# A change to a kernel

A Trainium2 kernel in raw Bass. Each change is traced through the code before it is run; then its result is given, and at the end why.

## The inputs

From the reference program:

~~~python
D_MODEL = 1024
BATCH = 1
SEQ = 1024
DEPTH = 1
N_HEADS = 8
HEAD_DIM = 64
N_KV_HEADS = 2
GROUP = N_HEADS // N_KV_HEADS
ATTN_WIDTH = N_HEADS * HEAD_DIM
KV_WIDTH = 2 * N_KV_HEADS * HEAD_DIM
N_NSA_BRANCHES = 3
CMP_BLOCK = 32
CMP_STRIDE = 16
CMP_HIDDEN = 64
SEL_BLOCK = 64
SEL_TOP_N = 16
WINDOW = 512
Q_BLOCK = 128
POOL_GROUPS = 4
POOL_GROUP_DIM = 128
POOL_WIDTH = POOL_GROUPS * POOL_GROUP_DIM
POOL_WINDOWS = (2, 4, 8, 16)
N_MIXERS = 2
D_FF = 4 * D_MODEL
IN_WIDTH = ATTN_WIDTH + N_NSA_BRANCHES * KV_WIDTH + N_NSA_BRANCHES * N_HEADS + POOL_WIDTH + N_MIXERS * D_MODEL
EPS = 1e-6
NEG = -1e30
FORCE = 1e6
kernel_name = "nsa_pool_gated_hybrid"
_drawn_inputs = setup_inputs
def setup_inputs(seed: int = 0) -> dict:
    key = jax.random.key(seed)
    ks = jax.random.split(key, 16)
    def nrm(k, shape, fan_in):
        return jax.random.normal(k, shape, jnp.float32) * (fan_in ** -0.5)
    def gain(k, shape):
        return 1.0 + 0.02 * jax.random.normal(k, shape, jnp.float32)
    return {
        "x": jax.random.normal(ks[0], (BATCH, SEQ, D_MODEL), jnp.float32),
        "norm1_g": gain(ks[1], (DEPTH, D_MODEL)),
        "w_in": nrm(ks[2], (DEPTH, D_MODEL, IN_WIDTH), D_MODEL),
        "cmp_pe": 0.02 * jax.random.normal(ks[3], (DEPTH, 2, CMP_BLOCK, HEAD_DIM), jnp.float32),
        "cmp_w1": nrm(ks[4], (DEPTH, 2, CMP_BLOCK, HEAD_DIM, CMP_HIDDEN), CMP_BLOCK * HEAD_DIM),
        "cmp_w2": nrm(ks[5], (DEPTH, 2, CMP_HIDDEN, HEAD_DIM), CMP_HIDDEN),
        "w_attn_proj": nrm(ks[6], (DEPTH, ATTN_WIDTH, D_MODEL), ATTN_WIDTH),
        "w_pool": nrm(ks[7], (DEPTH, POOL_GROUPS, POOL_GROUP_DIM, POOL_GROUP_DIM), POOL_GROUP_DIM),
        "pool_scale": gain(ks[8], (DEPTH, POOL_WIDTH)),
        "w_pool_proj": nrm(ks[9], (DEPTH, POOL_WIDTH, D_MODEL), POOL_WIDTH),
        "w_out": nrm(ks[10], (DEPTH, D_MODEL, D_MODEL), D_MODEL),
        "norm2_g": gain(ks[11], (DEPTH, D_MODEL)),
        "w_ff1": nrm(ks[12], (DEPTH, D_MODEL, D_FF), D_MODEL),
        "w_ff2": nrm(ks[13], (DEPTH, D_FF, D_MODEL), D_FF),
        "final_g": gain(ks[14], (D_MODEL,)),
    }
def setup_inputs(seed=0):
    import zlib
    import numpy as np
    out = dict(_drawn_inputs(seed))
    spreads = {}
    factors = {'norm1_g': 4.742,
     'cmp_pe': 200.0,
     'pool_scale': 18.338,
     'norm2_g': 13.312,
     'final_g': 23.653}
    for name, (base, spread) in spreads.items():
        noise = np.random.default_rng([zlib.crc32(name.encode()), seed]).standard_normal(out[name].shape)
        drawn = base * np.exp(spread * noise) if base else spread * noise
        out[name] = __import__('jax').numpy.asarray(drawn.astype(out[name].dtype))
    for name, factor in factors.items():
        out[name] = (out[name] * factor).astype(out[name].dtype)
    return out
~~~

## The kernel

This version passes the check below. Parts that the changes do not touch are left out, as marked.

~~~python
import concourse.bass as bass
from concourse import mybir
from contextlib import ExitStack
def hybrid_trunk(nc, x, norm1_g, w_in, cmp_pe, cmp_w1, cmp_w2, w_attn_proj, w_pool, pool_scale,
                 w_pool_proj, w_out, norm2_g, w_ff1, w_ff2, final_g, out):
    f32 = mybir.dt.float32
    f32r = mybir.dt.float32r
    ALU = mybir.AluOpType
    ACT = mybir.ActivationFunctionType
    P = 128
    S, D = x.shape[1], x.shape[2]
    KT = D // P
    TT = S // P
    HALF = 512
    FF = w_ff1.shape[2]
    HEADS, HD, GROUPS = 8, 64, 2
    GR = HEADS // GROUPS
# ... lines 18 to 29 left out
    U_POOL, U_GATE, U_KC, U_VC, U_KS, U_VS, U_KW, U_VW, U_Q = 0, 4, 5, 6, 7, 8, 9, 10, 11
# ... lines 31 to 35 left out
    HK = KT // 2
# ... lines 37 to 42 left out
    ITEMS = SETS * N_PROD
    DONE_ROUND = RP * N_PROD + QUADS * 2 * N_PROD
# ... lines 45 to 51 stand in the diff
    w_ap_u = w_attn_proj[0].rearrange("(k p) n -> p k n", p=P)
    w_pp_u = w_pool_proj[0].rearrange("(k p) n -> p k n", p=P)
# ... lines 54 to 57 left out
    with ctx:
        def sem(name):
            return ctx.enter_context(nc.semaphore(name))
        START = (nc.sbuf_base + 63) // 64 * 64
        END = nc.sbuf_usable_end
        cursor = [START]
# ... lines 64 to 68 left out
        def place(name, shape, dt=f32):
            off = cursor[0]
            cursor[0] += size_of(shape)
            assert cursor[0] <= END, (name, cursor[0] - END)
# ... lines 73 to 86 stand in the diff
        rs = place("rs", [P, 2, GR, 3])
        kC = place("kC", [P, GROUPS, CP], f32r)
        cursor[0] = (cursor[0] + 4095) // 4096 * 4096
# ... lines 90 to 94 left out
        ARENA = cursor[0]
        assert ARENA % 4096 == 0
        kS = place("kS", [P, GROUPS, S], f32r)
        kW = place("kW", [P, GROUPS, S], f32r)
        vS = place("vS", [P, TT, GROUPS, 2 * HD], f32r)
        vW = place("vW", [P, TT, GROUPS, 2 * HD], f32r)
# ... lines 101 to 128 left out
        GATE_STAGE = cursor[0]
        zst = place("zst", [P, 2, HALF])
        TC = place("TC", [P, CP_STEP * (TT - 1) + CP])
        cursor[0] = REGION
        xt = place("xt", [P, TT, D])
        after_x = cursor[0]
        assert after_x <= QUERIES
        cursor[0] = QUERIES
# ... lines 137 to 139 left out
        chid = place("chid", [HD, 2, GROUPS, CP])
        chid2 = place("chid2", [HD, GROUPS, 2, CP])
# ... lines 142 to 148 stand in the diff
        tA = place("tA", [P, PAD + S])
        tB = place("tB", [P, PAD + S])
        icnt = place("icnt", [P, 4, PAD])
        wp = place("wp", [P, 4, P])
        gate_t = place("gate_t", [P, TT * NG])
        assert cursor[0] <= after_x
        cursor[0] = STAGE
# ... lines 156 to 166 left out
        cursor[0] = GATE_STAGE
        gtd = place("gtd", [GW, S])
        cursor[0] = ARENA
# ... lines 170 to 175 left out
        TAIL = cursor[0]
# ... lines 177 to 180 left out
        cursor[0] = max(RAW, QUERIES - size_of([P, 2, S]))
# ... lines 182 to 184 left out
        def at(name, shape, offset, dt=f32):
            assert offset + size_of(shape) <= END + 24, name
            return nc.alloc_sbuf_tensor_at(name, shape, dt, offset=offset)
        TILE = HALF * 4
# ... lines 189 to 213 left out
        for q in range(RP):
            for c, name in enumerate(("A11", "A12", "A22", "S1", "S2", "S3", "S4")):
                for part in range(2):
                    hid[name, q, part] = at(f"h{name}_{q}_{part}", [P, HALF], hid_homes[q][2 * c + part], f32r)
                if name in ("S1", "S2", "S3", "S4"):
                    hid_raw[name, q] = at(f"h{name}_{q}_raw", [P, HALF], hid_homes[q][2 * c + 1])
        sqa = at("sqa", [P, S], TAIL + 14 * TILE)
        inv2 = at("inv2", [P, S], TAIL + 14 * TILE)
        sqt = at("sqt", [P, HALF], TAIL + 16 * TILE)
        raw = [at(f"raw{c}", [P, HK, P], WRAW + TILE * ((2, 3, 0, 1)[c])) for c in range(4)]
        raw_dn = [at(f"raw_dn{c}", [P, HK, P], WRAW + (4096, 6144, 0, 2048)[c]) for c in range(4)]
        RING = 4
        ring_hi = [at(f"ring_hi{c}", [P, HK, P], WHI + TILE * ((2 + c) % RING), f32r) for c in range(RING)]
        ring_lo = [at(f"ring_lo{c}", [P, HK, P], WLO + TILE * ((2 + c) % RING), f32r) for c in range(RING)]
        b11, b12, b21, b22 = (raw[c][:] for c in range(4))
        source = {I_B11: b11, I_B21: b21, I_T2: t2[:], I_T1: b11, I_T3: b12, I_B22: b22, I_T4: t2[:]}
# ... lines 230 to 239 stand in the diff
        psX = ctx.enter_context(nc.psum_tensor("psX", [P, 4, HALF], f32))
        psS0 = psU[:, 0:2, :].rearrange("p b n -> p (b n)")
        psS1 = psU[:, 2:4, :].rearrange("p b n -> p (b n)")
        proj = nc.dram_tensor("proj_scratch", [N1 * P, S], f32).ap()
        oscr = nc.dram_tensor("attn_scratch", [HEADS * HD, S], f32).ap()
        zscr = nc.dram_tensor("gate_scratch", [2 * D, S], f32).ap()
        resid = nc.dram_tensor("residual_scratch", [D, S], f32).ap()
        x_in = [sem(f"x_in{t}") for t in range(TT)]
        const_in, gain_t, gain_ready = sem("const_in"), sem("gain_t"), sem("gain_ready")
# ... lines 249 to 280 left out
        res = [sem("res0"), sem("res1")]
# ... lines 282 to 284 left out
        sq_ready = sem("sq_ready")
        sq_sum, ms_done, root2, inv_ready = sem("sq_sum"), sem("ms_done"), sem("root2"), sem("inv_ready")
# ... lines 287 to 295 stand in the diff
        def proj_col(n):
            return O_POOL + P * n if n < U_GATE else O_GATE if n == U_GATE else O_GATE - 6 * P + P * (n - U_KC) if n < U_Q \
# ... lines 298 to 301 left out
        def chunk(it, r):
            b = blocks(ITER[it][1])
            lo, hi = [round(len(b) * c / GR) for c in (r, r + 1)]
            return [(first_block[it] + k, *b[k]) for k in range(lo, hi)]
# ... lines 306 to 359 left out
        def hid_count(p, name):
            return hid_counts(p)[0] + HID_LO.index(name) + 1 if p < PAIRS - RP else hid_counts(p)[0] + HID_NAME.index(name) + 1
# ... lines 362 to 367 left out
        def up_bank(p, which):
            q = p % RP
            return {"X": psU[:, 2 * (p // RP % 2) + q], "Y": psX[:, q], "Z": psX[:, 2 + q]}[which]
        def down_bank(r, d, which, e):
            return {"X": psU[:, 2 * ((r + 1 + d) % 2) + e], "Y": psX[:, e], "Z": psX[:, 2 + e]}[which]
        def down_place(d, c, e):
            m = 4 * d + 2 * (c in (1, 2)) + e
# ... lines 375 to 380 stand in the diff
        @block.sync
        def _(sp):
            def load(n, src, slot):
                sp.wait_ge(w_hi, n - 1)
                sp.wait_ge(w_lo, n - 1)
                sp.dma_start(wraw[:, slot], src).then_inc(w_raw[slot], 16)
            sp.dma_start(g1row[:], norm1_g).then_inc(g1_in, 16)
            for t in range(TT // 2):
                sp.dma_start(xt[:, t, :], x[0, t * P:(t + 1) * P, :]).then_inc(x_in[t], 16)
            sp.dma_start(wraw[:, 0], w_in_u[:, :, bass.ds(proj_col(0), P)]).then_inc(w_raw[0], 16)
# ... lines 391 to 398 stand in the diff
                    sp.dma_start(cw1[:, b, :, s], cmp_w1[0][b, s * CSTRIDE:(s + 1) * CSTRIDE].rearrange("(j l) d h -> (l d) j h", l=2)).then_inc(cw_in, 16)
            sp.dma_start(cw2[:, :, 0:HD], cmp_w2[0].rearrange("b h e -> h b e")).then_inc(cw_in, 16)
            sp.dma_start(cw2[:, :, HD:], cmp_w2[0].rearrange("b h e -> h b e")).then_inc(cw_in, 16)
            sp.dma_start(pet[:], cmp_pe[0].rearrange("b (j l) d -> j b (l d)", l=2)).then_inc(cw_in, 16)
            def load_unit(n):
                if n < N1:
                    load(n, w_in_u[:, :, bass.ds(proj_col(n), P)], n % 2)
                elif n < N3:
                    q = n - NZ
                    load(n, w_in_u[:, :, bass.ds(O_MERGE + (q % 2) * D + (q // 2) * P, P)], n % 2)
# ... lines 409 to 420 left out
            def load_shifted(dst, unit, s):
                src = rows(unit).rearrange("(g d) t -> d g t", d=HD)
                sp.dma_start(dst[0:HD], src).then_inc(s, 16)
                sp.dma_start(dst[HD:P, :, 0:S - 1], src[:, :, 1:S]).then_inc(s, 16)
            def load_twice(dst, unit, s):
                src = rows(unit).rearrange("(g d) t -> d g t", d=HD)
                for side in range(2):
                    sp.dma_start(dst[side * HD:(side + 1) * HD], src).then_inc(s, 16)
            def load_q(it):
# ... lines 430 to 432 left out
                src = proj[U_Q * P + g * GR * HD:U_Q * P + (g + 1) * GR * HD, i * P:(i + 1) * P]
# ... lines 434 to 535 left out
            def store_res(m):
                for h in range(2):
                    cols = slice(h * HALF, (h + 1) * HALF)
                    sp.wait_ge(res[h], m + 1)
                    sp.dma_start(resid[m * P:(m + 1) * P, cols], xT[:, m, cols]).then_inc(st_res, 16)
# ... lines 541 to 543 left out
            def load_set(n, c):
# ... lines 545 to 547 left out
                if k < RP:
                    src = w_ff1_u[:, HK * half:HK * (half + 1), (2 * p + side) * P:(2 * p + side + 1) * P]
                    dst = raw[c][:]
                else:
                    src = w_ff2_u[:, HK * r + half:HK * (r + 1):2, 4 * P * d + 2 * P * side:4 * P * d + 2 * P * (side + 1)]
                    dst = raw[c][:].rearrange("p (q e) n -> p q (e n)", q=RP)
                sp.dma_start(dst, src).then_inc(up_in[c], 16)
# ... lines 555 to 571 left out
                sp.wait_ge(w_lo, past + I_B22 + 1)
                load_set(n, 3)
# ... lines 574 to 581 stand in the diff
                    sp.wait_ge(added[b][e], 16 * QUADS * (ROUNDS - 1))
            for i in range(HALVES):
                m, cols = i % KT, slice(i // KT * HALF, (i // KT + 1) * HALF)
# ... lines 585 to 598 stand in the diff
            def link(ins):
                count[0] += 1
                ins.then_inc(chain_p, 1)
                pool.wait_ge(chain_p, count[0])
            link(pool.memset(ident[:], 0.0))
            link(pool.affine_select(out=ident[:], in_=ident[:], compare_op=ALU.not_equal, fill=1.0, base=0,
                                    pattern=[[-1, P]], channel_multiplier=1))
            pool.memset(epsb[:], EPS)
            pool.memset(ones[:], 1.0).then_inc(consts, 1)
# ... lines 608 to 631 left out
            pool.wait_ge(xt_ready, TT)
# ... lines 633 to 647 left out
            for m in range(HK):
                for h in range(2):
                    s = 2 * m + h
                    pool.wait_ge(res[h], m + 1)
                    xs = xT[:, m, h * HALF:(h + 1) * HALF]
                    if m == 0:
                        pool.tensor_tensor(sqa[:, h * HALF:(h + 1) * HALF], xs, xs, ALU.mult).then_inc(sq_sum, 1)
                    else:
                        link(pool.tensor_tensor(sqt[:], xs, xs, ALU.mult))
                        pool.wait_ge(sq_sum, s)
                        pool.tensor_tensor(sqa[:, h * HALF:(h + 1) * HALF], sqa[:, h * HALF:(h + 1) * HALF], sqt[:],
                                           ALU.add).then_inc(sq_sum, 1)
                        pool.wait_ge(sq_sum, s + 1)
            pool.wait_ge(st_res, 16 * HALVES)
            for r in range(ROUNDS - 1):
                for d in range(QUADS):
                    for c in range(4):
                        for e in range(2):
                            rows, cols = down_place(d, c, e)
# ... lines 667 to 671 left out
                            pool.dma_start(resid[rows, cols], sums[b][e][:], accum_op=ALU.add).then_inc(added[b][e], 16)
        @block.scalar
        def _(act):
            def split_hi(n, slot, raw_count, first=False, used=None):
# ... lines 676 to 678 left out
                nc.scalar.activation(whi[:, slot], wraw[:, slot], ACT.Copy).then_inc(w_hi, 1)
            def square(t):
# ... lines 681 to 685 left out
                nc.scalar.activation(sqj[:], xt[:, t, :], ACT.Square, accum_out=ssum[:, t:t + 1]).then_inc(ss_ready, 1)
            def root(t):
                act.wait_ge(ss_ready, t + 1)
                nc.scalar.activation(msq[:, t:t + 1], ssum[:, t:t + 1], ACT.Sqrt, scale=1.0 / D, bias=epsb[:]).then_inc(rms_ready, 1)
            def h_high(t):
                act.wait_ge(xt_ready, t + 1)
                for q in range(2):
                    nc.scalar.activation(ahi[:, 4 * q:4 * q + 4, t * P:(t + 1) * P],
                                         turn_bank(t, q).rearrange("p (k t) -> p k t", k=4), ACT.Copy).then_inc(h_hi, 1)
            act.wait_ge(consts, 1)
            nc.scalar.activation(sqj[:, 0:1], ones[:, 0:1], ACT.Sqrt).then_inc(root_table, 1)
# ... lines 697 to 718 left out
            def evac_proj(n, slot, col, reuse=None):
# ... lines 720 to 722 left out
                nc.scalar.activation(stage[:, slot, 0:HALF], psU[:, proj_bank(n, 0)], ACT.Copy, scale=qscale[:, col]).then_inc(ev[0], 1)
            act.wait_ge(consts, 2)
            act.wait_ge(xs_ready, TT)
            def late_half_of_bias():
                act.wait_ge(misc, M_BIAS)
                nc.scalar.activation(cbh[:], psX[HD:P, (M_BIAS - 1) % 4, 0:4], ACT.Copy).then_inc(half_b, 1)
            def late_half_of(b):
                s = (M_KHID, M_VHID)[b]
                act.wait_ge(misc, s)
                nc.scalar.activation(cz[:], psX[HD:P, (s - 1) % 4, 0:P], ACT.Copy).then_inc(half_b, 1)
# ... lines 733 to 773 left out
            def exponentials(it, r, k):
                g, i = ITER[it]
                lo, hi = branch_cols(i)[k]
                if k == 0:
                    act.wait_ge(nb_ready, it * GR + r + 1)
                nc.scalar.activation(PB[it % 2][:, r, lo:hi], PB[it % 2][:, r, lo:hi], ACT.Exp,
                                     scale=2.0 ** -(g * GR + r + 1), bias=nb[:, it % 2, r, k:k + 1],
                                     accum_out=esum[:, it % 2, r, k:k + 1]).then_inc(exp_done, 1)
# ... lines 782 to 834 left out
            def mixed(m, u):
                act.wait_ge(xr_t, m + 1)
                nc.scalar.activation(xT[:, 0:4, bass.ds(P * m, P)],
                                     psX[:, 2 * u].rearrange("p (k t) -> p k t", k=4), ACT.Copy).then_inc(xT_a, 1)
                for h in range(2):
                    act.wait_ge(c_sum, 2 * m + h + 1)
                    nc.scalar.activation(ahi[:, bass.ds(m, 1), h * HALF:(h + 1) * HALF], ct[:, h:h + 1], ACT.Copy,
                                         scale=0.5).then_inc(c_hi, 1)
# ... lines 843 to 847 left out
            def item_hi(g):
# ... lines 849 to 867 left out
                nc.scalar.activation(weights_of(g)[0], raw_of(g), ACT.Copy).then_inc(w_hi, 1)
            def op_high(name, j):
                dst = ops[name, j, 0][:]
                if name in ("S1", "S2", "S4"):
                    act.wait_ge(op_raw, RAW_ORDER.index((name, j)) + 1)
                    nc.scalar.activation(dst, raws[name, j][:], ACT.Copy).then_inc(op_hi, 1)
                elif name == "S3":
                    act.wait_ge(op_raw, RAW_ORDER.index((name, j)) + 1)
                    nc.scalar.activation(dst, raws[name, j][:], ACT.Copy, scale=g2[:, j:j + 1]).then_inc(op_hi, 1)
                else:
                    m, h = {"A11": (j, 0), "A12": (j + HK, 0), "A22": (j + HK, 1)}[name]
                    act.wait_ge(res[h], m + 1)
                    nc.scalar.activation(dst, xT[:, m, h * HALF:(h + 1) * HALF], ACT.Copy, scale=g2[:, m:m + 1]).then_inc(op_hi, 1)
            def pre_product(j):
                nc.scalar.activation(raws["S1", j][:], xT[:, j, HALF:], ACT.Copy, scale=g2[:, j:j + 1]).then_inc(pre_ready, 1)
            def square_x(m, h):
                act.wait_ge(sq_sum, 2 * m + h)
                nc.scalar.activation(sqt[:], xT[:, m, h * HALF:(h + 1) * HALF], ACT.Square).then_inc(sq_ready, 1)
            for m in range(KT):
# ... lines 887 to 893 left out
                if m < HK:
                    op_high("A11", j)
                    act.wait_ge(res[1], m + 1)
# ... lines 897 to 914 left out
            def copy_up(p, i):
# ... lines 916 to 920 left out
                nc.scalar.activation(sums[b][q][:], up_bank(p, which), ACT.Copy).then_inc(copied, 1)
            def copy_down(r, d, i, e):
# ... lines 923 to 929 left out
                nc.scalar.activation(sums[b][e][:], down_bank(r, d, which, e), ACT.Copy).then_inc(copied, 1)
            def hidden_hi(p, c):
                t = sums[SUM_TILE[c]][p % RP][:]
                act.wait_ge(relued, 4 * p + c + 1)
                nc.scalar.activation(t, t, ACT.Square).then_inc(squared, 1)
                if c < 3 or p >= PAIRS - RP:
                    if p == 1 and c == 0:
                        act.wait_ge(st_res, 16 * HALVES)
                    act.wait_ge(squared, 4 * p + c + 1)
                    nc.scalar.activation(hid[HID_NAME[c], p % RP, 0][:], t, ACT.Copy).then_inc(hid_hi, 1)
            def hidden_sums_hi(p, names):
                for name in names:
                    act.wait_ge(hid_sum, 4 * p + ("S1", "S2", "S4", "S3").index(name) + 1)
                    nc.scalar.activation(hid[name, p % RP, 0][:], hid_raw[name, p % RP][:], ACT.Copy).then_inc(hid_hi, 1)
            def root2_of():
                for h in range(2):
                    act.wait_ge(ms_done, 2)
                    nc.scalar.activation(inv2[:, h * HALF:(h + 1) * HALF], psU[:, 2 + h], ACT.Sqrt, scale=1.0 / D, bias=epsb[:]).then_inc(root2, 1)
            for r in range(ROUNDS):
                for k in range(SETS if r < ROUNDS - 1 else RP):
                    p, d = RP * r + k, k - RP
                    for i in range(N_PROD):
# ... lines 952 to 967 left out
                        if p == 0 and i == I_T4:
                            for c in (1, 2, 3):
# ... lines 970 to 994 stand in the diff
            def link(ins):
                count[0] += 1
# ... lines 997 to 1005 left out
            def normalize(t):
                dve.wait_ge(rms_ready, t + 1)
                nc.vector.reciprocal(msq[:, t:t + 1], msq[:, t:t + 1]).then_inc(rstd_ready, 1)
                dve.wait_ge(rstd_ready, t + 1)
                xs = xt[:, t, :].rearrange("p (h n) -> p h n", h=2)
                nc.vector.scalar_tensor_tensor(out=xs, in0=xs, scalar=msq[:, t:t + 1], in1=g1b,
                                               op0=ALU.mult, op1=ALU.mult).then_inc(xs_ready, 1)
# ... lines 1013 to 1032 left out
            h_low(4)
            normalize(6)
            h_low(5)
# ... lines 1036 to 1042 stand in the diff
                if reuse is not None:
                    dve.wait_ge(st_proj[slot], reuse)
                nc.vector.tensor_scalar(stage[:, slot, HALF:], psU[:, proj_bank(n, 1)], qscale[:, col], None, ALU.mult).then_inc(ev[1], 1)
            step = [0]
            def wait_misc():
                step[0] += 1
                dve.wait_ge(misc, step[0])
                return psX[:, (step[0] - 1) % 4]
            def pool_mix(k):
                cur, bufs = up[:, k], [tA, tB]
                for d in range(k + 1):
                    nxt = bufs[d % 2]
                    link(nc.vector.tensor_tensor(nxt[:, PAD:], cur[:, PAD:], cur[:, PAD - 2 ** d:PAD + S - 2 ** d], ALU.add))
# ... lines 1056 to 1061 left out
            def take_y(s):
                k, h = s // 2, s % 2
                ps = wait_misc()
                nc.vector.tensor_scalar(yraw[:, k, h * HALF:(h + 1) * HALF], ps, psc[:, k:k + 1], None,
                                        ALU.mult).then_inc(misc_ev, 1)
# ... lines 1067 to 1071 left out
            def key_lo(b, dst, src):
                dve.wait_ge(k_hi, b + 1)
                nc.vector.tensor_tensor(dst[HD:P], src[HD:P], dst[HD:P].bitcast(f32), ALU.subtract).then_inc(k_ready, 1)
            n2 = GROUPS * NCMP
            def hidden(b):
# ... lines 1077 to 1085 left out
                nc.vector.tensor_tensor(cv[:, 0:n2], cv[:, 0:n2], cu[:, b, 0:n2], ALU.mult).then_inc(gelu_arg, 1)
# ... lines 1087 to 1108 left out
            for n in range(N1):
# ... lines 1110 to 1117 left out
                if n == 0:
                    dve.wait_ge(pad_ready, 1)
                    nc.vector.reciprocal(icnt[:], icnt[:]).then_inc(icnt_ready, 1)
# ... lines 1121 to 1129 left out
                if n == 7:
                    ps = wait_misc()
                    dve.wait_ge(half_b, 1)
                    nc.vector.tensor_tensor(cb[:], ps[0:HD, 0:4:2], cbh[:, 1:4:2], ALU.add).then_inc(misc_ev, 1)
# ... lines 1134 to 1150 left out
                if n == 12:
                    ps = wait_misc()[:, 0:TT * GW].rearrange("p (t c) -> p t c", t=TT)
                    nc.vector.tensor_copy(gate_t[:].rearrange("p (t c) -> p t c", t=TT), ps[:, :, 32:GW]).then_inc(gate_low, 1)
                    dve.wait_ge(gate_low, 1)
                    nc.vector.tensor_tensor(gate_t[:].rearrange("p (t c) -> p t c", t=TT), ps[:, :, 0:NG],
                                            gate_t[:].rearrange("p (t c) -> p t c", t=TT), ALU.add).then_inc(gate_sum, 1)
                    dve.wait_ge(gate_tanh, 1)
                    link(nc.vector.tensor_scalar(gates[:].rearrange("p t h b -> p (t h b)"), gate_t[:], 1.0, 0.5, ALU.add, ALU.mult))
                    nc.vector.tensor_scalar(gates[:, 0, :, 0:1], gates[:, 0, :, 0:1], cvalid[:, 0:1], None, ALU.mult).then_inc(misc_ev, 1)
# ... lines 1160 to 1163 left out
            def maxima(it, r):
# ... lines 1165 to 1178 left out
                nc.vector.tensor_tensor_reduce(out=row[:, r, a:b], in0=psS1[:, 0:b - a], in1=TW[:, (WIN_TILES + 1) * P - (b - a):],
                                               scale=1.0, scalar=-3e38, op0=ALU.add, op1=ALU.max, accum_out=mx[:, it % 2, r, 1:2])
# ... lines 1181 to 1185 left out
            def weights(it, r):
# ... lines 1187 to 1196 left out
                lo, hi = branch_cols(i)[2]
# ... lines 1198 to 1241 left out
            for h in range(2):
                cols = slice(h * HALF, (h + 1) * HALF)
                part_lo(ylo[:, :, cols], yraw[:, :, cols], yhi[:, :, cols], h + 1)
            part_lo(olo[:, 0:2], oraw[0][:], ohi[:, 0:2], 3)
            for h in range(2):
                cols = slice(h * HALF, (h + 1) * HALF)
# ... lines 1248 to 1250 left out
            def mix(n, m, u):
# ... lines 1252 to 1264 left out
                for h in range(2):
                    cols = slice(h * HALF, (h + 1) * HALF)
# ... lines 1267 to 1278 left out
            def item_lo(g):
                dve.wait_ge(w_hi, N5 + g + 1)
                hi, lo = weights_of(g)
# ... lines 1282 to 1298 left out
            def op_rawly(name, j):
# ... lines 1300 to 1304 left out
                if name == "S1":
                    dve.wait_ge(pre_ready, j + 1)
                    src, other, col, op1 = xT[:, m, HALF:], dst, m, ALU.add
                elif name == "S2":
                    dve.wait_ge(op_raw, RAW_ORDER.index(("S1", j)) + 1)
                    src, other, col, op1 = xT[:, j, 0:HALF], raws["S1", j][:], j, ALU.subtract
                else:
                    dve.wait_ge(op_raw, RAW_ORDER.index(("S2", j)) + 1)
                    src, other, col, op1 = xT[:, m, 0:HALF], raws["S2", j][:], m, ALU.add
                nc.vector.scalar_tensor_tensor(out=dst, in0=src, scalar=g2[:, col:col + 1], in1=other,
                                               op0=ALU.mult, op1=op1).then_inc(op_raw, 1)
            def op_low(name, j):
                dve.wait_ge(op_hi, HI_ORDER.index((name, j)) + 1)
                hi, lo = ops[name, j, 0][:].bitcast(f32), ops[name, j, 1][:]
# ... lines 1319 to 1321 left out
                if name == "S3":
                    src, col = raws[name, j][:], j
                else:
                    col, h = {"A11": (j, 0), "A12": (j + HK, 0), "A22": (j + HK, 1)}[name]
                    src = xT[:, col, h * HALF:(h + 1) * HALF]
                nc.vector.scalar_tensor_tensor(out=lo, in0=src, scalar=g2[:, col:col + 1], in1=hi, op0=ALU.mult,
                                               op1=ALU.subtract).then_inc(op_lo, 1)
            def residual(m, h):
                n, cols = N4 + m, slice(h * HALF, (h + 1) * HALF)
# ... lines 1331 to 1373 left out
            def norm2_factor(h):
                cols = slice(h * HALF, (h + 1) * HALF)
                dve.wait_ge(root2, h + 1)
                nc.vector.reciprocal(inv2[:, cols], inv2[:, cols]).then_inc(inv_ready, 1)
            SUM_BANK = ("Z", "X", "Y", "X")
            def add_up(p, i):
# ... lines 1380 to 1383 left out
                nc.vector.tensor_tensor(t, up_bank(p, SUM_BANK[c]), t, ALU.add).then_inc(summed, 1)
            def relu(p, c):
# ... lines 1386 to 1389 left out
                if c == 3:
# ... lines 1391 to 1393 left out
                    src = up_bank(p, "X")
                else:
                    dve.wait_ge(summed, summed_up(p, c))
                    src = t
                nc.vector.scalar_tensor_tensor(out=t, in0=src, scalar=0.0, in1=inv2[:, tokens(c)], op0=ALU.max,
                                               op1=ALU.mult).then_inc(relued, 1)
# ... lines 1400 to 1405 left out
            def hidden_sums(p, names):
# ... lines 1407 to 1409 left out
                for name in names:
                    if name == "S1":
                        dve.wait_ge(squared, 4 * p + 4)
                        nc.vector.tensor_tensor(s1, a21, a22, ALU.add).then_inc(hid_sum, 1)
# ... lines 1414 to 1418 left out
                    else:
                        dve.wait_ge(hid_sum, 4 * p + 2)
                        nc.vector.tensor_tensor(s4, a12, s2, ALU.add).then_inc(hid_sum, 1)
# ... lines 1422 to 1427 left out
            def add_down(r, d, i, e):
# ... lines 1429 to 1432 left out
                nc.vector.tensor_tensor(t, down_bank(r, d, SUM_BANK[c], e), t, ALU.add).then_inc(summed, 1)
            for r in range(ROUNDS):
                for k in range(SETS if r < ROUNDS - 1 else RP):
                    p, d = RP * r + k, k - RP
                    for i in range(N_PROD):
# ... lines 1438 to 1474 left out
                            hidden_lo(p, 0)
                        if k < RP and p and i == I_T3:
# ... lines 1477 to 1490 stand in the diff
                m, h = i % KT, i // KT
                cols = slice(h * HALF, (h + 1) * HALF)
# ... lines 1493 to 1506 stand in the diff
                nc.tensor.matmul(ps, whi[:, slot, w], hi[:, k, cols], start=start, stop=False)
                nc.tensor.matmul(ps, whi[:, slot, w], lo[:, k, cols], start=False, stop=False)
                return nc.tensor.matmul(ps, wlo[:, slot, w], hi[:, k, cols], start=False, stop=stop)
            def unit(n, slot, hi, lo, bank, before):
                pe.wait_ge(w_lo, n + 1)
                for h in range(2):
                    part(h, 0, KT, slot, hi, lo, bank, before)
            def part(h, k0, k1, slot, hi, lo, bank, before=None):
                for k in range(k0, k1):
                    if before:
                        before(h, k)
                    last = three(psU[:, bank + h], slot, k, k, hi, lo, slice(h * HALF, (h + 1) * HALF), k == 0, k == KT - 1)
                if k1 == KT:
# ... lines 1520 to 1541 left out
            pe.wait_ge(h_lo, TT // 2)
# ... lines 1543 to 1546 left out
            part(0, 4, KT, 0, ahi, alo, 0)
            turn_x(6)
# ... lines 1549 to 1556 stand in the diff
                    if k == 0:
                        pe.wait_ge(h_lo, 4 * (h + 1))
# ... lines 1559 to 1563 left out
            def gate_unit(n, slot, before):
                pe.wait_ge(w_lo, n + 1)
                for h in range(2):
                    cols = slice(h * HALF, (h + 1) * HALF)
# ... lines 1568 to 1630 left out
            for n in range(N1):
                if n < 2:
                    pe.wait_ge(gain_ready, 1)
# ... lines 1634 to 1789 left out
            def out_before(m, first):
                def before(h, k):
# ... lines 1792 to 1795 left out
                    if k == 0 and not first:
                        pe.wait_ge(res[h], m - 1)
# ... lines 1798 to 1800 left out
            def up_product(p, i):
                name, which = PRODUCTS[i]
                g = item(p // RP, N_PROD * (p % RP) + i)
                hi, lo = weights_of(g)
# ... lines 1805 to 1807 left out
                if i == 0 and r == 0:
                    pe.wait_ge(res[q], KT - 1)
# ... lines 1810 to 1824 left out
                for k in range(HK):
                    if p == 0:
                        pe.wait_ge(op_lo, LO_ORDER.index((name, k)) + 1)
# ... lines 1828 to 1832 left out
            def down_product(r, d, i, e):
                name, which = PRODUCTS[i]
                g = item(r, N_PROD * (RP + d) + i)
                hi, lo = weights_of(g)
# ... lines 1837 to 1867 left out
            def down_part(g, h, ps, first):
                hi, lo = weights_of(g)
# ... lines 1870 to 1879 left out
            def norm2_sums():
                pe.wait_ge(sq_sum, 2 * KT)
                for h in range(2):
                    nc.tensor.matmul(psU[:, 2 + h], ones[:], sqa[:, h * HALF:(h + 1) * HALF], start=True, stop=True).then_inc(ms_done, 1)
            for r in range(ROUNDS):
# ... lines 1885 to 1890 left out
                    break
                for d in range(QUADS):
# ... lines 1893 to 1905 stand in the diff
                    pe.wait_ge(w_lo, N5 + N_LAST + i + 1)
                if i < 2:
                    pe.wait_ge(copied, copied_down(ROUNDS - 2, 1, 3, i))
                elif i < 4:
                    pe.wait_ge(relued, 4 * (PAIRS - RP + i - 2) + 4)
# ... lines 1911 to 1920 stand in the diff
def kernel(**inputs):
    import numpy as _np
# ... lines 1923 to 1938 left out
~~~

## The check

Each version is built for the chip and then run in the instruction-level simulator with its race detector on. The run must end, and the outputs must be finite and agree with the reference within bounds. A version can fail by a data race, a semaphore race, a deadlock, NaN or inf, wrong values, a read of memory that it has not written, or a refusal by the build. The simulator fills memory that was never written with NaN and refuses most reads of bytes that still belong to an earlier tile.

## Change 1, to the kernel above

~~~diff
--- before.py
+++ after.py
@@ -45,7 +45,7 @@
     COPIES = 3 * RP + 8 * QUADS
     SUMS = 3 * RP + 6 * QUADS
     HALVES = 2 * KT
-    FIN_STEP = KT + 1
+    GAINS = 2 * KT + 4
     M_BIAS, M_KHID, M_VHID, M_CMP, M_POOL, M_VS, M_GATE, M_VW, N_MISC = 2, 3, 5, 6, 14, 15, 17, 18, 19
     GELU_C = 0.7978845608028654
     w_in_u = w_in[0].rearrange("(k p) n -> p k n", p=P)
@@ -73,14 +73,14 @@
             return nc.alloc_sbuf_tensor_at(name, shape, dt, offset=off)
         ident = place("ident", [P, P])
         ones = place("ones", [P, P])
-        gcol = place("gcol", [P, KT + 4])
-        g2, psc = gcol[:, 0:KT], gcol[:, KT:]
+        gcol = place("gcol", [P, GAINS])
+        g2, psc, gf = gcol[:, 0:KT], gcol[:, KT:KT + 4], gcol[:, KT + 4:]
         qscale = place("qscale", [P, N1])
         ssum = place("ssum", [P, TT])
         msq = place("msq", [P, TT])
-        epsb = place("epsb", [P, 1])
+        singles = place("singles", [P, 2])
+        epsb, cvalid = singles[:, 0:1], singles[:, 1:2]
         gates = place("gates", [P, TT, HEADS, 3])
-        cvalid = place("cvalid", [P, 1])
         mx = place("mx", [P, 2, GR, 3])
         nb = place("nb", [P, 2, GR, 3])
         esum = place("esum", [P, 2, GR, 3])
@@ -142,7 +142,7 @@
         assert cursor[0] <= STAGE
         cursor[0] = STAGE
         sqj = place("sqj", [P, D])
-        grow = place("grow", [KT + 4, P])
+        grow = place("grow", [GAINS, P])
         g1row = place("g1row", [1, D])
         cursor[0] = REGION
         up = place("up", [P, 4, PAD + S])
@@ -230,10 +230,9 @@
         cursor[0] = ARENA + 16384
         last_hi = place("last_hi", [P, HK, HK, P], f32r)
         last_lo = place("last_lo", [P, HK, HK, P], f32r)
-        cursor[0] = ARENA
-        gfb = place("gfb", [P, D])
-        sqo = place("sqo", [P, D])
-        ost = place("ost", [P, 2, D])
+        ost = at("ost", [P, 4, D], TAIL)
+        sqs = at("sqs", [P, 2, HALF], TAIL + 8 * TILE)
+        sqf = at("sqf", [P, 2, HALF], TAIL + 10 * TILE)
         cursor[0] = ARENA + 32768
         xF = place("xF", [P, KT, S])
         psU = ctx.enter_context(nc.psum_tensor("psU", [P, 4, HALF], f32))
@@ -287,9 +286,10 @@
         relued, squared, hid_hi, hid_lo, hid_sum = sem("relued"), sem("squared"), sem("hid_hi"), sem("hid_lo"), sem("hid_sum")
         st_res, ld_res = sem("st_res"), [sem(f"ld_res{c}") for c in range(4)]
         added = [[sem(f"added{b}_{e}") for e in range(2)] for b in range(4)]
-        gf_in, fin_t, fin_ss, fin_rms, fin_r, fin_o = (sem("gf_in"), sem("fin_t"), sem("fin_ss"),
-                                                             sem("fin_rms"), sem("fin_r"), sem("fin_o"))
-        st_out = [sem("st_out0"), sem("st_out1")]
+        fin_sq, fin_x, fin_add = sem("fin_sq"), sem("fin_x"), sem("fin_add")
+        fin_ss, fin_rms, fin_r, fin_t = sem("fin_ss"), sem("fin_rms"), sem("fin_r"), sem("fin_t")
+        fin_o = [sem("fin_oV"), sem("fin_oA")]
+        st_out = [sem(f"st_out{c}") for c in range(4)]
         def raw_need(n):
             twice = [c for c in range(N3, N4 + 1) if c <= n and c % 2 == n % 2]
             return 16 * (n // 2 + 1) + 16 * len(twice)
@@ -375,6 +375,8 @@
             return slice(m * P, (m + 1) * P), tokens(c)
         def fin_bank(t):
             return (psU if t >= 6 else psX)[:, 2 * (t % 2):2 * (t % 2) + 2].rearrange("p b n -> p (b n)")
+        def sum_bank(h):
+            return psU[:, 0, 0:4] if h else psX[:, 3, 0:4]
         def turn_bank(t, q):
             return psX[:, 2 * (t % 2) + q]
         block = ctx.enter_context(nc.Block())
@@ -391,8 +393,8 @@
             for t in range(TT // 2, TT):
                 sp.dma_start(xt[:, t, :], x[0, t * P:(t + 1) * P, :]).then_inc(x_in[t], 16)
             sp.dma_start(wraw[:, 1], w_in_u[:, :, bass.ds(proj_col(1), P)]).then_inc(w_raw[1], 16)
-            for lo, src in ((0, norm2_g), (KT, pool_scale)):
-                gain_rows = src[0].rearrange("(k p) -> k p", p=P)
+            for lo, src in ((0, norm2_g[0]), (KT, pool_scale[0]), (KT + 4, final_g)):
+                gain_rows = src.rearrange("(k p) -> k p", p=P)
                 sp.dma_start(grow[lo:lo + gain_rows.shape[0]], gain_rows).then_inc(const_in, 16)
             for s in range(2):
                 for b in range(2):
@@ -574,8 +576,8 @@
             for m in range(KT):
                 load_down(m, N5 + N_LAST - N_PROD + (I_T3, I_T3, I_T4, I_T4)[m] + 1 if m < 4 else N5 + N_LAST + m - 4 + 1)
             def store_out(t):
-                sp.wait_ge(fin_o, t + 1)
-                sp.dma_start(out[0, t * P:(t + 1) * P, :], ost[:, t % 2]).then_inc(st_out[t % 2], 16)
+                sp.wait_ge(fin_o[t % 2], t // 2 + 1)
+                sp.dma_start(out[0, t * P:(t + 1) * P, :], ost[:, t % 4]).then_inc(st_out[t % 4], 16)
             sp.wait_ge(u_done, up_done(PAIRS - 1, N_PROD - 1))
             for b in range(4):
                 for e in range(2):
@@ -585,14 +587,12 @@
                 if i >= 4:
                     sp.wait_ge(ld_res[i % 4], 16 * (i // 4))
                 sp.dma_start(xF[:, m, cols], resid[m * P:(m + 1) * P, cols]).then_inc(ld_res[i % 4], 16)
-                if i == 7:
-                    sp.dma_start(gfb[:], final_g.partition_broadcast(P)).then_inc(gf_in, 16)
             for t in range(TT // 2):
                 store_out(t)
             for t in range(TT // 2, TT):
                 store_out(t)
-            for s in range(2):
-                sp.wait_ge(st_out[s], 16 * TT // 2)
+            for c in range(4):
+                sp.wait_ge(st_out[c], 32)
         @block.gpsimd
         def _(pool):
             count = [0]
@@ -970,25 +970,35 @@
                                 hidden_hi(p, c)
                         if k < RP and p and i in HID_AT:
                             hidden_hi(p, HID_AT[i])
-            def square_f(t):
+            def square_f(i):
+                h, m = divmod(i, KT)
+                cols = slice(h * HALF, (h + 1) * HALF)
+                act.wait_ge(res[h], KT + m + 1)
+                if m and (i - 2) % KT and i >= 2:
+                    act.wait_ge(fin_add, (i - 2) - (i - 2) // KT)
+                nc.scalar.activation(sqf[:, i % 2] if m else sqs[:, h], xF[:, m, cols], ACT.Square).then_inc(fin_sq, 1)
+                act.wait_ge(fin_sq, i + 1)
+                nc.scalar.activation(xF[:, m, cols], xF[:, m, cols], ACT.Copy, scale=gf[:, m:m + 1]).then_inc(fin_x, 1)
+            def root_f(h):
+                act.wait_ge(fin_ss, h + 1)
+                nc.scalar.activation(msq[:, 4 * h:4 * h + 4], sum_bank(h), ACT.Sqrt, scale=1.0 / D, bias=epsb[:]).then_inc(fin_rms, 1)
+            def result(t):
+                act.wait_ge(fin_r, t // 4 + 1)
                 act.wait_ge(fin_t, t + 1)
-                if t:
-                    act.wait_ge(fin_ss, t)
-                nc.scalar.activation(sqo[:], fin_bank(t), ACT.Square, accum_out=ssum[:, t:t + 1]).then_inc(fin_ss, 1)
-            def root_f(t):
-                act.wait_ge(fin_ss, t + 1)
-                nc.scalar.activation(msq[:, t:t + 1], ssum[:, t:t + 1], ACT.Sqrt, scale=1.0 / D, bias=epsb[:]).then_inc(fin_rms, 1)
+                if t >= 4:
+                    act.wait_ge(st_out[t % 4], 16)
+                nc.scalar.activation(ost[:, t % 4], fin_bank(t), ACT.Copy, scale=msq[:, t:t + 1]).then_inc(fin_o[1], 1)
             for m in range(RING, KT):
                 item_hi(N_LAST + m)
             for i in range(HALVES):
-                if FIN_STEP <= i < FIN_STEP + TT // 2:
-                    square_f(i - FIN_STEP)
-                    root_f(i - FIN_STEP)
-            for t in range(TT // 2, TT):
-                square_f(t)
-                if t > TT // 2:
-                    root_f(t - 1)
-            root_f(TT - 1)
+                square_f(i)
+                if i == KT + 1:
+                    root_f(0)
+                if i in (KT + 3, KT + 5):
+                    result(i - KT - 2)
+            root_f(1)
+            for t in (5, 7):
+                result(t)
         @block.vector
         def _(dve):
             count = [0]
@@ -1036,7 +1046,7 @@
             normalize(7)
             h_low(6)
             dve.wait_ge(gain_t, 1)
-            nc.vector.tensor_copy(gcol[:], psU[:, 3, 0:KT + 4]).then_inc(gain_ready, 1)
+            nc.vector.tensor_copy(gcol[:], psU[:, 3, 0:GAINS]).then_inc(gain_ready, 1)
             h_low(7)
             def evac_proj(n, slot, col, reuse=None):
                 dve.wait_ge(u_done, 2 * n + 2 if n else 3)
@@ -1477,14 +1487,22 @@
                             hidden_lo(p, 1)
                         if k < RP and i == I_T4 and r == ROUNDS - 1:
                             hidden_lo(p, 3)
+            def add_square_f(i):
+                h, m = divmod(i, KT)
+                if m:
+                    dve.wait_ge(fin_sq, i + 1)
+                    if m > 1:
+                        dve.wait_ge(fin_add, i - h - 1)
+                    nc.vector.tensor_tensor(sqs[:, h], sqs[:, h], sqf[:, i % 2], ALU.add).then_inc(fin_add, 1)
+            def inverse_f(h):
+                dve.wait_ge(fin_rms, h + 1)
+                nc.vector.reciprocal(msq[:, 4 * h:4 * h + 4], msq[:, 4 * h:4 * h + 4]).then_inc(fin_r, 1)
+                dve.wait_ge(fin_r, h + 1)
             def result(t):
-                dve.wait_ge(fin_rms, t + 1)
-                nc.vector.reciprocal(msq[:, t:t + 1], msq[:, t:t + 1]).then_inc(fin_r, 1)
-                dve.wait_ge(fin_r, t + 1)
-                if t >= 2:
-                    dve.wait_ge(st_out[t % 2], 16 * (t // 2))
-                nc.vector.scalar_tensor_tensor(out=ost[:, t % 2], in0=fin_bank(t), scalar=msq[:, t:t + 1], in1=gfb[:],
-                                               op0=ALU.mult, op1=ALU.mult).then_inc(fin_o, 1)
+                dve.wait_ge(fin_t, t + 1)
+                if t >= 4:
+                    dve.wait_ge(st_out[t % 4], 16)
+                nc.vector.tensor_scalar(ost[:, t % 4], fin_bank(t), msq[:, t:t + 1], None, ALU.mult).then_inc(fin_o[0], 1)
             for m in range(RING, KT):
                 item_lo(N_LAST + m)
             for i in range(HALVES):
@@ -1493,14 +1511,16 @@
                 dve.wait_ge(ld_res[i % 4], 16 * (i // 4 + 1))
                 dve.wait_ge(u_done, last_done(i))
                 nc.vector.tensor_tensor(xF[:, m, cols], psU[:, i % 4], xF[:, m, cols], ALU.add).then_inc(res[h], 1)
-                if i == FIN_STEP:
-                    dve.wait_ge(gf_in, 16)
-                if FIN_STEP <= i < FIN_STEP + TT // 2:
-                    result(i - FIN_STEP)
-            for t in range(TT // 2, TT):
-                if t > TT // 2:
-                    result(t - 1)
-            result(TT - 1)
+                if i:
+                    add_square_f(i - 1)
+                if i == KT + 2:
+                    inverse_f(0)
+                if i in (KT + 3, KT + 5):
+                    result(i - KT - 3)
+            add_square_f(HALVES - 1)
+            inverse_f(1)
+            for t in (4, 6):
+                result(t)
         @block.tensor
         def _(pe):
             def three(ps, slot, k, w, hi, lo, cols, start, stop):
@@ -1549,8 +1569,8 @@
             pe.wait_ge(w_lo, 2)
             part(0, 0, 2, 1, ahi, alo, proj_bank(1, 0))
             turn_x(7)
-            pe.wait_ge(const_in, 32)
-            nc.tensor.transpose(psU[:, 3, 0:KT + 4], grow[:], ident[0:KT + 4, 0:KT + 4]).then_inc(gain_t, 1)
+            pe.wait_ge(const_in, 48)
+            nc.tensor.transpose(psU[:, 3, 0:GAINS], grow[:], ident[0:GAINS, 0:GAINS]).then_inc(gain_t, 1)
             part(0, 2, KT, 1, ahi, alo, proj_bank(1, 0))
             def proj_before(n, peeled):
                 def before(h, k):
@@ -1893,13 +1913,29 @@
                     for i in range(N_PROD):
                         for e in range(2):
                             down_product(r, d, i, e)
-            def last_turn(t):
-                pe.wait_ge(res[t // (TT // 2)], 2 * KT)
-                if 2 <= t < 6:
-                    pe.wait_ge(fin_o, t - 1)
-                for k in range(KT):
+            def last_turn(t, k0, k1):
+                h = t // 4
+                if k0 == 0:
+                    if t == 1:
+                        pe.wait_ge(fin_rms, 1)
+                    elif 2 <= t < 6:
+                        pe.wait_ge(fin_o[t % 2], t // 2)
+                    elif t >= 6:
+                        pe.wait_ge(res[1], KT + (6 if t == 6 else 8))
+                    if t == 6:
+                        pe.wait_ge(fin_rms, 2)
+                for k in range(k0, k1):
+                    pe.wait_ge(fin_x, KT * h + k + 1)
                     last = nc.tensor.transpose(fin_bank(t)[:, k * P:(k + 1) * P], xF[:, k, t * P:(t + 1) * P], ident[:])
-                last.then_inc(fin_t, 1)
+                if k1 == KT:
+                    last.then_inc(fin_t, 1)
+            def square_sums(h):
+                pe.wait_ge(fin_add, (KT - 1) * (h + 1))
+                if h:
+                    pe.wait_ge(res[1], KT + 5)
+                for t in range(4):
+                    last = nc.tensor.matmul(sum_bank(h)[:, t:t + 1], sqs[:, h, t * P:(t + 1) * P], ones[:, 0:1], start=True, stop=True)
+                last.then_inc(fin_ss, 1)
             for i in range(HALVES):
                 h = i // KT
                 if i < KT:
@@ -1911,10 +1947,19 @@
                 else:
                     pe.wait_ge(res[(i - 4) // KT], KT + (i - 4) % KT + 1)
                 down_part(N_LAST + i % KT, h, psU[:, i % 4], i % KT == 0)
-                if FIN_STEP - 1 <= i < FIN_STEP - 1 + TT // 2:
-                    last_turn(i - (FIN_STEP - 1))
-            for t in range(TT // 2, TT):
-                last_turn(t)
+                if i == KT + 1:
+                    square_sums(0)
+                if KT + 2 <= i < KT + 6:
+                    last_turn(i - KT - 2, 0, KT)
+                if i == HALVES - 2:
+                    last_turn(4, 0, 6)
+                    last_turn(5, 0, 6)
+            last_turn(7, 0, 7)
+            square_sums(1)
+            last_turn(4, 6, KT)
+            last_turn(5, 6, KT)
+            last_turn(7, 7, KT)
+            last_turn(6, 0, KT)
 _INS = ['x', 'norm1_g', 'w_in', 'cmp_pe', 'cmp_w1', 'cmp_w2', 'w_attn_proj', 'w_pool', 'pool_scale',
         'w_pool_proj', 'w_out', 'norm2_g', 'w_ff1', 'w_ff2', 'final_g']
 _OUTS = [((1, 1024, 1024), 'float32')]
~~~

### Trace

1. Hunks in order.
- `GAINS = 2*KT+4` = 20 replaces `FIN_STEP`.
- `gcol` becomes [128,20], with views `g2` 0:8, `psc` 8:12, `gf` 12:20. `singles` holds `epsb` and `cvalid`. `grow` becomes [20,128].
- `gfb`, `sqo` and the old `ost` go. `ost` [P,4,D] sits at TAIL (8 TILE), `sqs` at TAIL+8 TILE, `sqf` at TAIL+10 TILE (2 TILE each).
- New semaphores: `fin_sq`, `fin_x`, `fin_add`, `fin_o[2]`, `st_out[4]`. `sum_bank(h)` is psX bank 3 or psU bank 0, columns 0:4.
- sync: three gain loads, stores by `t % 4`, no `gfb` load.
- scalar: `square_f`, `root_f`, `result` for odd t. vector: `add_square_f`, `inverse_f`, `result` for even t. tensor: `last_turn` in pieces, `square_sums`.

2. Gains. Rows 0:8, 8:12 and 12:20 of `grow` are filled by three DMAs, 48 in all, and `pe.wait_ge(const_in, 48)` needs all three. `final_g` has shape [1024], so `src.rearrange("(k p) -> k p", p=P)` is [8,128]. The transpose takes [20,128] to [128,20] with a 20x20 identity. `gcol` is copied whole. Is `const_in` used elsewhere? Any other use lies in omitted lines; the printed one is consistent.

3. Small constants. `epsb[:]` on an AP view is [P,1]; `cvalid[:, 0:1]` also works. `pool.memset(epsb[:], EPS)` writes column 0. Whoever writes `cvalid` is not printed, but the name still resolves. `gcol` grows 32 bytes and the two singletons merge; START is followed by 4096 rounding before ARENA. `size_of` is omitted, so no exact sum can be formed, but growth is small.

4. Memory of the tail tiles. `sqa`/`inv2` are at TAIL+14 TILE (2 TILE), `sqt` at TAIL+16. The new tiles end at TAIL+12 TILE, so `inv2` is clear of them. What lives in TAIL..TAIL+12 TILE earlier? The homes of `hid`, `sums`, `ops` are omitted. `last_hi`/`last_lo` lie at ARENA+16384 with 8·8·128·4 = 32768 bytes each by the shape [P,HK,HK,P] = 4·4·128·4 = 8192 bytes, ending ARENA+32768. `xF` takes ARENA+32768 for 32768 bytes, ending ARENA+65536. Does TAIL overlap `xF`? TAIL is the cursor after omitted places. The first writes to `sqs` come on scalar after `res[0] >= KT+1`, thus after the first last-round product (`u_done`), whereas `hid` may be read through the last product. If a hidden tile of a half lay there, the half-1 products would still read it. This depends on the omitted `hid_homes`.

5. First write of `ost`: vector `result(0)` at i = 11, after `fin_t >= 1`; at that time PE still runs last-round products for half 1 (i up to 15), reading `hid` operands. Again homes decide; the printed lines do not.

6. Vector loop. At i it adds `xF[:, m, cols]`, then increments `res[h]`. `res` had reached 8 per half earlier, so h=0, m=0 gives `res[0]` = 9, matching `KT + m + 1`. `square_f(0)` writes `sqs[:,0]`, `fin_sq` = 1, then scales `xF` in place, `fin_x` = 1. Does the in-place copy race the square's read? `act.wait_ge(fin_sq, i+1)` orders it. `add_square_f(1)` waits `fin_sq >= 2`, adds `sqf[:,1]`; `fin_add` = 1. m=2: waits `fin_add >= i-h-1` = 1. m=7: waits 6, `fin_add` = 7. Second half i=8: m=0, `sqs[:,1]`, no add. i=9: m=1, `fin_add` = 8. i=10: waits 10-1-1 = 8. i=15: `fin_add` = 14.

7. `sqf` reuse. At i=3, m=3: `(i-2)%8` = 1, waits `fin_add >= 1`, the add of item 1. i=2: `(0)%8` = 0, no wait, since item 0 used `sqs`; `sqf[:,0]` is free. i=9: (7), waits 7-0 = 7, item 7's add. i=10: (8)%8 = 0 skips; slot 0's last user was item 6, whose add was count 6, covered by the wait for 7 at i=9. i=11: 9-1 = 8, item 9. i=8 uses `sqs[:,1]`. Clean.

8. PSUM use. `down_part` at i uses psU bank i%4. `square_sums(0)` after i=9 waits `fin_add >= 7`, writes psX bank 3. psX was last read by the down round's copies and adds; PE reached i≥10 after waits `copied`/`relued` for psU banks only. Was psX bank 3 (Z, e=1) evacuated? `fin_add >= 7` follows vector items issued after all its `add_down`, and scalar items after `copy_down`, and vector's tensor ops read psX earlier in its queue. ACT's strict FIFO with `fin_sq` completing puts copies before. Closed by `fin_add` chained through both.

9. `last_turn(0)` after i=10: `fin_bank(0)` = psX banks 0,1; waits `fin_x >= k+1`. `sum_bank(0)` is bank 3, not touched. `last_turn(1)` at i=11: psX banks 2,3, waits `fin_rms >= 1`, the read of the sums. `last_turn(2)` at i=12: `fin_o[0] >= 1`; `last_turn(3)` at i=13: `fin_o[1] >= 1`. `last_turn(4)` after i=14: `fin_o[0] >= 2`; `last_turn(5)`: `fin_o[1] >= 2`. Pieces 0:6 need `fin_x >= 14`, items 8..13. These banks match: 0,2,4 on psX 0-1, 1,3,5 on 2-3.

10. Deadlock order. PE i=14 needs `res` for item 10; i=12 needs item 8. Vector at i=11 does `result(0)`: needs `fin_t >= 1`, from `last_turn(0)`, placed after `down_part` 10; vector needs `u_done` of 11 first, which PE issues before `last_turn(1)` and after `last_turn(0)`. Fine. `inverse_f(0)` at i=10 needs `fin_rms` 1: scalar `root_f(0)` after `square_f(9)`, needing `fin_ss` after PE's `down_part` 9 and `fin_add` 7 (done by vector i=8). `square_f(9)` needs `res[1] >= 10`, vector item 9. Fine. Vector i=13 `result(2)` needs `fin_t >= 3`, `last_turn(2)` at PE i=12, needing `fin_o[0] >= 1` (vector i=11). Scalar `result(1)` at i=11 needs `fin_t >= 2`, from PE after i=11, and `fin_r`. Meanwhile vector i=12 needs no scalar beyond `fin_sq` 12, given by `square_f(11)` before `result(1)`. `result(3)` at i=13 follows `square_f(13)`, needs `fin_t >= 4`, PE after i=13, needing `fin_o[1] >= 1`. Good. `last_turn(4,0,6)` before `down_part(15)` needs `fin_o[0] >= 2` and `fin_x >= 14`; all produced without item 15.

11. `last_turn(7,0,7)`: `fin_bank(7)` = psU banks 2,3. It waits `res[1] >= 16`, so vector has read items 14 and 15. Then `fin_x` up to 15. `square_sums(1)` waits `fin_add >= 14`, writes psU bank 0; item 12's read is `res[1] >= 13`. Then 4, 5 and 7 finish with `fin_x >= 16`. `last_turn(6)` uses psU 0,1, waits `res[1] >= 14` and `fin_rms >= 2`.

12. Completion order of `fin_t`: 0,1,2,3, then 4,5,7,6. `result(5)` waits 6, right. Scalar `result(7)` waits `fin_t >= 8`, after both; vector `result(6)` waits 7, but the seventh increment is from `last_turn(7)`, so is bank 6 ready? `last_turn(6)` issues after `last_turn(7, 7, KT)`, so `fin_t` = 7 means tiles 4, 5 and 7 are done and tile 6 is not.

13. Does another wait cover it? `def result(t)` on vector waits `fin_t, t + 1` = 7 and `st_out[2] >= 16`, the store of tile 2. `fin_o[0]`, `fin_r` give nothing about the transposes of tile 6. So the vector read of psU banks 0,1 may run while PE writes eight transposes there. `last_turn(6)` itself waits for `res[1] >= 14` and `fin_rms >= 2`, both long met. Nothing orders the last `fin_t` increment before the vector read: a read-after-write race and a PSUM bank conflict.

14. Remaining places. Scalar `result(7)` waits 8, safe for tile 7. `st_out[c]` gets two stores, final wait 32; reuse waits 16 are ordered since the second store follows. `msq` columns 4h..4h+3 match t//4: `act.wait_ge(fin_r, t//4+1)` covers scalar and `inverse_f` covers vector. `fin_o[0]` before `store_out(6)`: 4 increments, fine. `ones` as `rhs` [P,1] fp32 with `sqs` fp32 is legal; `sum_bank` columns each start a group, but every column is a single product, so cleared bits do no harm.

15. Weighing. Hidden homes under TAIL stay unseen and carry no verdict. The one fault on the printed lines is tile 6: its wait admits the increment of tile 7, so vector reads psU 0,1 unordered with the transposes. The forecast is a data race reported by the detector.

Verdict before the run: it fails with a data race (chance of passing: 6 in 100).

### Result

The version failed with a data race.

~~~text
PsumBankConflict: PSUM bank conflict (core 0): DVE READ(psU) and the earlier PE WRITE(psU) both use PSUM bank 0, partitions 0-31, and nothing orders them: the earlier instruction is PE instruction #6636 and engine DVE is only synchronized with PE instructions through #6632.
Prior Instruction I-16166 :  PE Matmult wait:S[fin_x]>=12 out=[dt.float32@psU_set+384:[[2048, 128], [1, 128]]] in=[dt.float32@ident_49_set:[[128, 128], [1, 128]], dt.float32@xF_264_set+3840:[[8192, 128], [1, 128]]] start_tensor_calc=True stop_tensor_calc=True is_transpose=True tile_size=(128, 128) tile_position=(0, 0) 
Current Instruction I-8122 : DVE TensorScalarPtr wait:S[st_out2]>=16 out=[dt.float32@ost_261_set+2048:[[4096, 128], [1, 1024]]] in=[dt.float32@psU_set:[[2048, 128], [1, 1024]], dt.float32@msq_54_set+6:[[8, 128], [1, 1]]] op0=AluOpType.mult reverse0=False op1=AluOpType.bypass reverse1=False apply_transpose=False is_tensor_scalar_addr=False is_scalar_tensor_tensor=False is_tensor_tensor_scan=False negate_second_output=False  update:S[fin_oV]++1
~~~

## Trying a fix

Step 12 found it. `xF_264_set+3840` is k = 3 of tile 6, waiting `fin_x` 12 as PE #6636. The DVE read has `msq_54_set+6`, also tile 6, but `dve.wait_ge(fin_t, t + 1)` asks for 7. Tile 6 finishes eighth, so its reader must wait for 8.

~~~diff
--- before.py
+++ after.py
@@ -1500,5 +1500,5 @@
                 dve.wait_ge(fin_r, h + 1)
             def result(t):
-                dve.wait_ge(fin_t, t + 1)
+                dve.wait_ge(fin_t, TT if t == 6 else t + 1)
                 if t >= 4:
                     dve.wait_ge(st_out[t % 4], 16)
~~~

All eight `fin_t` increments include the one on the last transpose of tile 6, so the read of psU banks 0 and 1 now follows every write. No cycle arises: `last_turn(6, 0, KT)` needs only `res[1]`, `fin_rms` and `fin_x`, all supplied before `result(6)`. The scalar wait of 8 already covers tile 7. The conflict came almost at the end, so little is left to be hidden; numerical bounds and the last stores remain the risk. Chance of passing: 92 in 100.

The patched version passed the check.

The pass confirms that a wait for eight `fin_t` increments covers tile 6, though the patched version was not run on a chip. It cures the fault and changes only that wait. Scalar's `result(7)` still waits for 8 where its own tile gives the seventh increment, so it also waits for tile 6's transposes. A wait of 7 there would suffice.

## Why change 1 failed

A counting wait shows how many increments came, not which tile gave them, so it names a tile only by that tile's place in the tensor queue. Before change 1 the turns ran in ascending order, which made `t + 1` right. The Trainium skill's PSUM page says that a TensorE write and a VectorE read at once in one bank and quadrant raise `PSUM_COLLISION` and mostly return wrong data, so a chip could fail too.

The trace in hindsight. Steps 12 and 13 decided it: the order 4, 5, 7, 6 against a wait for 7, with no other wait covering tile 6.

Step 4 is false in "8·8·128·4 = 32768 bytes each": HK is 4, so each is 4·4·128·4 = 8192 bytes, as the same sentence goes on to say. Step 8 is false in "PE reached i≥10": `square_sums(0)` follows `if i == KT + 1`, so i = 9. It is also false in "psX was last read by the down round's copies and adds". The last round runs `k < RP`, the up products, and `up_bank` puts their Y and Z in psX, so the up copies and adds read it last. They too precede the final items in the scalar and vector queues, so the step's conclusion stands.

Steps 4 and 5 rested on the omitted `hid_homes`. The patched version keeps those placements and passed, so the simulator had no objection there. Step 3's writer of `cvalid` was also unseen.

To carry over. When a change reorders the producers behind a counting semaphore, list the increments in issue order, where they come from one queue that completes in order, as here, and check that each consumer's wait value is at least the position of its own producer, whatever the tile's index. A larger value is still safe if the increments it adds can arrive without that consumer.
